# A change to a kernel

A Trainium2 kernel in raw Bass. Each change is traced through the code before it is run; then its result is given, and at the end why.

## The inputs

From the reference program:

~~~python
D_MODEL = 1024
BATCH = 1
SEQ = 256
DEPTH = 1
HG_HEADS = 4
HG_HEAD_K = 128
HG_HEAD_V = 128
HG_KEY = HG_HEADS * HG_HEAD_K
HG_VAL = HG_HEADS * HG_HEAD_V
GLA_HEADS = 4
GLA_HEAD_K = 64
GLA_HEAD_V = 128
GLA_KEY = GLA_HEADS * GLA_HEAD_K
GLA_VAL = GLA_HEADS * GLA_HEAD_V
GLA_GATE_RANK = 16
GLA_GATE_NORMALIZER = 16.0
MIX_WIDTH = HG_VAL + GLA_VAL
IN_SPLITS = (HG_KEY, HG_KEY, HG_VAL, HG_VAL, GLA_KEY, GLA_KEY, GLA_VAL, GLA_GATE_RANK, GLA_VAL)
IN_WIDTH = sum(IN_SPLITS)
CHUNK = 64
PEER_HEADS = 8
PEER_N_KEYS = 128
PEER_N_EXPERTS = PEER_N_KEYS * PEER_N_KEYS
PEER_QUERY_DIM = 256
PEER_HALF = PEER_QUERY_DIM // 2
PEER_TOPK = 16
PEER_BLOCK = 128
EPS = 1e-6
N_BRANCH = 4
BRANCH_W = D_MODEL // 2
DN_HEADS = 4
DN_DK = BRANCH_W // DN_HEADS
DN_DV = BRANCH_W // DN_HEADS
DN_CHUNK = 64
CONV_W = 4
GM_GROUPS = 4
GM_CH = BRANCH_W // GM_GROUPS
GM_CHUNK = 128
SW_HEADS = 8
SW_KV_HEADS = 2
SW_HD = BRANCH_W // SW_HEADS
SW_WINDOW = 128
SW_BLOCK = 128
MEM_LEN = 256
def setup_inputs(seed=0):
    out = dict(first_inputs(seed))
    for name, value in second_inputs(seed + 1).items():
        if name != "x":
            out[name + "_2"] = value
    return out
def setup_inputs(seed=0):
    import zlib
    import numpy as np
    out = dict(_drawn_inputs(seed))
    spreads = {}
    factors = {'hg_lower_logits': 4.292,
     'hg_norm_g': 3.03,
     'gla_norm_g': 2.877,
     'norm_mem_2': 6.334,
     'sinks_2': 120.897,
     'dn_norm_2': 4.532,
     'gm_norm_2': 8.0,
     'spatial_b_2': 5.462,
     'norm2_g': 2.878}
    for name, (base, spread) in spreads.items():
        noise = np.random.default_rng([zlib.crc32(name.encode()), seed]).standard_normal(out[name].shape)
        drawn = base * np.exp(spread * noise) if base else spread * noise
        out[name] = __import__('jax').numpy.asarray(drawn.astype(out[name].dtype))
    for name, factor in factors.items():
        out[name] = (out[name] * factor).astype(out[name].dtype)
    return out
~~~

## The kernel

This version passes the check below. Parts that the changes do not touch are left out, as marked.

~~~python
import concourse.bass as bass
from concourse import mybir
from contextlib import ExitStack
F32 = mybir.dt.float32
F32R = mybir.dt.float32r
U32 = mybir.dt.uint32
I32 = mybir.dt.int32
U8 = mybir.dt.uint8
ALU = mybir.AluOpType
ACT = mybir.ActivationFunctionType
AX = mybir.AxisListType
P = 128
D = 1024
T = 256
NT = T // P
KC = D // P
HALF = KC // 2
EPS = 1e-6
TILE = 512
# ... lines 20 to 23 left out
NF = 6
# ... lines 25 to 27 left out
PH = 8
HP = 2 * PH
NKEY = 128
TOP = 16
SLOTS = PH * TOP
NEG = -3.0e38
UNITS = NT * PH // 2
# ... lines 35 to 42 stand in the diff
MEM_STEPS = 48
WQ_HOMES = 3
DNQ, DNK, DNV, DNZ, DNBA, GMU, GMV, GMZ, SWQ, SWKV, SWZ, XMQ, XMZ, GATES = (
# ... lines 46 to 49 left out
SH, SHD = 8, 64
XH = 4
HEAD = 128
# ... lines 53 to 58 left out
SW_BANKS = ((4, 5), (2, 3, 6, 7))
# ... lines 60 to 63 left out
PIECES = PIECES1 + [f"{name}{s}" for name in ("dnq", "dnk", "dnv", "dnz", "gmu", "gmv", "gmz", "swq") for s in range(2)] + ["swkv"]
PIECES += [f"{name}{s}" for name in ("swz", "xmq", "xmz") for s in range(2)]
PIECES += [f"gate{_n}{_h}{_s}" for _n in range(2) for _h in range(2) for _s in range(2)]
# ... lines 67 to 72 stand in the diff
    shape[dim] = n
    return a.broadcast_to(shape)
def head_rows(h):
    if h < 4:
        return h, slice(0, P)
    g = h - 4
    return 4 + g // 2, slice(64 * (g % 2), 64 * (g % 2) + 64)
PLACE = [0, 1, 4, 5, 2, 6, 3, 7]
def build(nc, t, out):
    ctx = ExitStack()
    with ctx:
        def sb(name, shape, dt=F32):
            return ctx.enter_context(nc.sbuf_tensor(name, shape, dt))
        def sem(name):
            return ctx.enter_context(nc.semaphore(name))
# ... lines 88 to 90 left out
        resid = sb("resid", [P, NT, D])
# ... lines 92 to 98 left out
        mhalf = sb("mhalf", [P, 16])
# ... lines 100 to 109 left out
        ps = ctx.enter_context(nc.psum_tensor("ps", [P, 8, TILE], F32))
# ... lines 111 to 167 left out
        mixT = take1(KC, T)
# ... lines 169 to 178 left out
        x0_then_norm_f_loaded = sem("x0_then_norm_f_loaded")
# ... lines 180 to 184 left out
        tile_loaded = [sem(f"tile_loaded{i}") for i in range(2)]
# ... lines 186 to 190 left out
        sumsq_done = sem("sumsq_done")
        rstd_done = sem("rstd_done")
        scaled_done = sem("scaled_done")
# ... lines 194 to 214 left out
        orstd_done = sem("orstd_done")
        mixed_done = sem("mixed_done")
        wout_done = sem("wout_done")
# ... lines 218 to 224 stand in the diff
        soft_done = sem("soft_done")
        dot_done = sem("dot_done")
        diag_done = sem("diag_done")
        v_done = sem("v_done")
        hq0a_then_mkv_moved = sem("hq0a_then_mkv_moved")
        peer_out = sem("peer_out")
# ... lines 231 to 235 left out
        piece_no = {name: k for k, name in enumerate(pieces)}
        loaded_pieces = [name for name in pieces if name[:2] != "up"]
        load_no = {name: k for k, name in enumerate(loaded_pieces)}
        raw2, hi2, lo2 = (v[:].rearrange("p s a n -> p s (a n)") for v in (raw, hi, lo))
        def piece_slot(name):
            k = piece_no[name]
# ... lines 242 to 245 left out
        def piece_loads(name):
            k, s = load_no[name], raw_slot(name)
            return 16 * (k // 2 + 1 if k < NP1 else loads_p[s] + (k - NP1) // 2 + 1)
# ... lines 249 to 273 left out
        scaled_p = takeP(NT, D)
# ... lines 275 to 294 left out
        dots = takeP(NT, SLOTS)
        gel = takeP(NT, SLOTS)
        wcol = takeP(NT, SLOTS)
        diag = takeP(DIAGS, P)
        gain_row = cross.rearrange("p h i -> p (h i)")
# ... lines 300 to 308 left out
        row_home["mixT"] = mixT.rearrange("p c t -> p (c t)")
        row_home["memT"] = memT.rearrange("p c t -> p (c t)")
        row_home["ring0"], row_home["ring1"] = ring_half[0], ring_half[1]
        row_home["mkv"] = sqtmp.rearrange("p n d -> p (n d)")
# ... lines 313 to 332 stand in the diff
            return a.rearrange("p (b two m) -> p b two m", two=2, m=m)[:, :, 1, :]
        def kept_until(n, tau):
            return 4 + NT * (n - 1) + tau + 1
        quarters = (slice(0, P // 2), slice(P // 2, P))
# ... lines 337 to 342 left out
        hn_ps = [ps[:, 6:8, :].rearrange("p b n -> p (b n)"), ps[:, 0:2, :].rearrange("p b n -> p (b n)")]
        take2 = arena(big[:], NKEY * T)
        u1 = take2(3108)
        u2 = take2(2048)
# ... lines 347 to 358 left out
        prob = take2(3072)
        probT = take2(3072)
        xmz = take2(NT, TILE)
        rows = take2(656)
        window = take2(2, P)
        gm_gain, dn_gain = rows[:, 0:TILE], rows[:, TILE:TILE + P]
        a_log, dt_bias, sinks = rows[:, 640:644], rows[:, 644:648], rows[:, 648:656]
        scaled2 = u1[:, 0:2048].rearrange("p (n d) -> p n d", n=NT)
# ... lines 367 to 373 stand in the diff
        rep = u3.rearrange("p (a h m) -> p a h m", a=3, h=TH)
        a3 = arena(u3, 3072)
# ... lines 376 to 387 left out
        baT = prob[0:2 * DH, 2048:2048 + T]
        wsT = probT[:, 0:4 * P].rearrange("p (g q) -> p g q", g=4)
# ... lines 390 to 398 left out
        meansq_f, mean_f, rstd_f = (take_small(NT) for _ in range(3))
        meansq_x, mean_x, rstd_x = (take_small(NT) for _ in range(3))
# ... lines 401 to 422 left out
        hg_then_mean_done = sem("hg_then_mean_done")
# ... lines 424 to 426 left out
        piece_hi = sem("piece_hi")
        piece_lo = sem("piece_lo")
# ... lines 429 to 498 left out
        hq0a_then_dnq0a_hi = sem("hq0a_then_dnq0a_hi")
# ... lines 500 to 530 left out
        def _(sp):
            for n, loaded in enumerate((x0_then_norm_f_loaded, x1_then_out_stored)):
                sp.dma_start(resid[:, n], t["x"][0, n * P:(n + 1) * P, :]).then_inc(loaded, 16)
            sp.dma_start(raw2[:, 0, 0:D], t["pieces"][0][:, 0:D]).then_inc(hq0a_then_mkv_moved, 16)
            sp.dma_start(raw2[:, 0, D:2 * D], t["pieces"][0][:, D:2 * D]).then_inc(tile_loaded[0], 16)
            def load_piece(k):
                slot = raw_slot(loaded_pieces[k])
                if k == NP1 or k == NP1 + 1:
                    sp.wait_ge(v_done, home_free(f"ring{slot}"))
                elif k >= 2:
                    sp.wait_ge(piece_lo, piece_no[loaded_pieces[k - 2]] + 1)
                sp.dma_start(raw2[:, slot], t["pieces"][k]).then_inc(tile_loaded[slot], 16)
            w_mem = t["w_mem_kv_2"].rearrange("(c p) n -> p c n", p=P)
            for k in range(1, NP1):
                if loaded_pieces[k] == "wo11":
                    sp.wait_ge(mem_T, 4)
                    sp.wait_ge(cols_then_mem_loaded, 64)
                    sp.dma_start(mixT, w_mem[:, :, T:2 * T]).then_inc(cols_then_mem_loaded, 16)
# ... lines 549 to 551 left out
                    sp.dma_start(gF, w_mem[:, 0:NF, 0:T]).then_inc(cols_then_mem_loaded, 16)
                    sp.dma_start(index_work.rearrange("p (c a) b -> p c (a b)", c=2), w_mem[:, NF:KC, 0:T]).then_inc(cols_then_mem_loaded, 16)
                if loaded_pieces[k] == "hgate0":
# ... lines 555 to 561 stand in the diff
                if i == 2:
                    sp.wait_ge(wout_done, 4)
                elif i >= WQ_HOMES:
                    sp.wait_ge(*query_used(i - WQ_HOMES))
                src = t["peer_w_q"][:, i * T:(i + 1) * T].rearrange("(c p) n -> p c n", p=P)
                sp.dma_start(wq_view(i), src).then_inc(query_then_mv_loaded[i % WQ_HOMES], 16)
            for k in range(2):
                sp.wait_ge(*query_used(PH - 2 + k))
# ... lines 570 to 579 stand in the diff
            sp.wait_ge(v_done, home_free("mixT"))
            sp.dma_start(wsT, t["spatial_w_t"].rearrange("p (g q) -> p g q", g=4)).then_inc(rows_loaded, 16)
            for k in range(NP1 + 2, len(loaded_pieces)):
# ... lines 583 to 596 left out
            sp.wait_ge(piece_lo, piece_no["up01"] + 1)
            sp.dma_start(norm_post, t["norm_post_2"][0].partition_broadcast(P)).then_inc(rows_loaded, 16)
# ... lines 599 to 604 left out
        def _(pool):
            steps = [0]
            def link(ins):
                steps[0] += 1
                ins.then_inc(pool_step, 1)
                pool.wait_ge(pool_step, steps[0])
# ... lines 611 to 615 left out
            pool.memset(mhalf[:], -0.5).then_inc(pool_step, 1)
# ... lines 617 to 625 left out
            for n in range(NT):
                pool.wait_ge(sumsq_done, 1 + n)
                rsqrt(rstd[:, n:n + 1], mean[:, n:n + 1], sumsq[:, n:n + 1], D, mhalf[:, 0:1]).then_inc(rstd_done, 1)
            for l in range(LEVELS):
# ... lines 630 to 637 left out
                pool.tensor_tensor(d[:, :, 1, :], c[:, :, 1, :], mid, ALU.subtract)
                pool.tensor_tensor(d[:, :, 0, :], mid, c[:, :, 0, :], ALU.subtract).then_inc(lvl_exponent, 1)
                if l == 4:
                    pool.wait_ge(sumsq_done, 4)
                    rsqrt(rstd_m, mean_m, sumsq_m, D, mhalf[:, 0:NT]).then_inc(rstd_done, 1)
            pool.wait_ge(lvl_scaled, LEVELS - 1)
            last = cum[:, :, P - 1:P].broadcast_to([P, NF, P])
            pool.tensor_tensor(dec[:, 1, :, 0:P], last, cum[:, :, 0:P], ALU.subtract).then_inc(lvl_exponent, 1)
            for n in range(NT):
                pool.wait_ge(osum_done, n + 1)
                rsqrt(rstd_o[:, n], mean_o[:, n], sumsq_o[:, n], P, mhalf[:, 0:HEADS1]).then_inc(orstd_done, 1)
            for n in range(NT):
                pool.wait_ge(sumsq_done, 5 + n)
                rsqrt(rstd_h[:, n:n + 1], mean_h[:, n:n + 1], sumsq_h[:, n:n + 1], D, mhalf[:, 0:1]).then_inc(rstd_done, 1)
            mv_used = (group_done, group_no["mv1"] + 1)
# ... lines 653 to 674 stand in the diff
            pool.wait_ge(gmv_sq, 2)
            rsqrt(rstd_v, mean_v, sumsq_v, TILE, mhalf[:, 0:NT]).then_inc(gmv_rstd, 1)
            for n in range(NT):
                pool.wait_ge(dosum_done, n + 1)
                rsqrt(rstd_a[:, n], mean_a[:, n], sumsq_a[:, n], HEAD, mhalf[:, 0:DH]).then_inc(dors_done, 1)
            for n in range(NT):
                pool.wait_ge(sumsq_done, 10 + n + 1)
                link(pool.tensor_scalar(mean_p[:, n:n + 1], meansq_p[:, 0, n:n + 1], EPS, None, ALU.add))
            for n in range(NT):
                pool.wait_ge(sumsq_done, 10 + NT + n + 1)
                link(pool.tensor_tensor(mean_p[:, n:n + 1], mean_p[:, n:n + 1], meansq_p[:, 1, n:n + 1], ALU.add))
                pool.tensor_tensor(rstd_p[:, n:n + 1], mean_p[:, n:n + 1], mhalf[:, 0:1], ALU.pow).then_inc(rstd_done, 1)
        @block.scalar
        def _(act):
            steps = [0]
            def link(ins):
                steps[0] += 1
                ins.then_inc(act_step, 1)
                act.wait_ge(act_step, steps[0])
            act.dma_start(cols[:], t["cols"]).then_inc(cols_then_mem_loaded, 16)
            act.dma_start(gate_up.rearrange("p a n -> p (a n)"), t["gla_w_gate_up"][0]).then_inc(params_loaded, 16)
            act.dma_start(gnorm[:, 0], t["hg_norm_g"][0].partition_broadcast(P)).then_inc(params_loaded, 16)
            act.dma_start(gnorm[:, 1], t["gla_norm_g"][0].partition_broadcast(P)).then_inc(params_loaded, 16)
            for n, loaded in enumerate((x0_then_norm_f_loaded, x1_then_out_stored)):
                act.wait_ge(loaded, 16)
                act.activation(sqtmp[:, n], resid[:, n], ACT.Square, accum_out=sumsq[:, n:n + 1]).then_inc(sumsq_done, 1)
# ... lines 701 to 709 left out
            def copy_hi_T(n_before, gcol, chunks=range(KC)):
                for c in chunks:
                    act.wait_ge(transposed, n_before + c // 2 + 1)
                    src = ps[:, 4 + c // 2, (c % 2) * T:(c % 2 + 1) * T]
                    act.activation(xh[:, c], src, ACT.Copy, scale=cols[:, gcol + c:gcol + c + 1]).then_inc(actT_done[0], 1)
            def copy_hi_tiles(n_before, *names):
                for n in range(NT):
                    for half in range(2):
                        act.wait_ge(transposed, n_before + 2 * n + half + 1)
                        act.activation(xh[:, 4 * half:4 * half + 4, n * P:(n + 1) * P], ps[:, 4 + 2 * n + half, :].rearrange("p (c t) -> p c t", c=4), ACT.Copy).then_inc(actT_done[0], 1)
# ... lines 720 to 722 left out
            def piece_split_hi(name):
# ... lines 724 to 726 left out
                else:
                    act.wait_ge(tile_loaded[raw_slot(name)], piece_loads(name))
                if k == NP1 or k == NP1 + 1:
                    act.wait_ge(v_done, home_free(f"ring{2 + piece_slot(name)}"))
                elif k >= 2:
                    act.wait_ge(*piece_used(next_piece(name, -2)))
                act.activation(part_of(hi2, name), raw_piece(name), ACT.Copy).then_inc(piece_hi, 1)
# ... lines 734 to 736 left out
            act.activation(hi2[:, 0, 0:D], raw2[:, 0, 0:D], ACT.Copy).then_inc(hq0a_then_dnq0a_hi, 1)
            act.wait_ge(cols_then_mem_loaded, 16)
            copy_hi_T(0, C_N1, range(HALF))
            act.wait_ge(tile_loaded[0], 16)
            act.activation(hi2[:, 0, D:2 * D], raw2[:, 0, D:2 * D], ACT.Copy).then_inc(piece_hi, 1)
# ... lines 742 to 763 left out
            act.activation(glowT[0:RANK], ps[0:RANK, gbank("glow"), 0:T], ACT.Copy).then_inc(group_out, 1)
# ... lines 765 to 788 left out
            for l in range(1, LEVELS):
                level_decay(l)
                if l == 3:
                    act.wait_ge(cols_then_mem_loaded, 32)
                    for n in range(NT):
                        act.activation(sqtmp[:, n], memtok[:, n], ACT.Square, accum_out=sumsq_m[:, n:n + 1]).then_inc(sumsq_done, 1)
                if l == 4:
                    act.wait_ge(rstd_done, 3)
                    act.wait_ge(sumsq_done, 4)
                    for n in range(NT):
                        act.activation(memtok[:, n], memtok[:, n], ACT.Copy, scale=rstd_m[:, n:n + 1]).then_inc(mem_scaled, 1)
# ... lines 800 to 807 left out
            for c in range(KC):
                act.wait_ge(mem_T, c // 2 + 1)
                act.activation(memT[:, c], ps[:, c // 2, (c % 2) * T:(c % 2 + 1) * T], ACT.Copy, scale=cols[:, C_MEM + c:C_MEM + c + 1]).then_inc(memT_done, 1)
            act.wait_ge(lvl_scores, 2 * (LEVELS + 1) + 1)
            act.activation(cross.rearrange("p h i -> p (h i)"), ps[:, 6:8, :].rearrange("p b n -> p (b n)"), ACT.Copy).then_inc(cross_out, 1)
            for n in range(NT):
                act.wait_ge(o_done, n + 1)
                act.activation(sqtmp[:, n], ps[:, 4 + 2 * n:6 + 2 * n, :].rearrange("p b n -> p (b n)"), ACT.Square).then_inc(osq_done, 1)
# ... lines 816 to 818 left out
            for n in range(NT):
                act.wait_ge(h_done, 3 + n)
                act.activation(vtok[:, n], resid[:, n], ACT.Square, accum_out=sumsq_h[:, n:n + 1]).then_inc(sumsq_done, 1)
            copy_out_T(8, actT, C_N2)
            def out_scores(i):
                act.wait_ge(sub_done, i + 1)
                act.activation(ssb[:, :, 2 * i:2 * i + 2].rearrange("p n a j -> p n (a j)"), ps[:, 2, :].rearrange("p (n m) -> p n m", n=NT), ACT.Copy).then_inc(sub_out, 1)
            def out_query(i):
                out_group(f"wq{i // 2}{i % 2}", feat(qT[:, 2 * i:2 * i + 2]), ACT.Copy)
            def out_memory(g):
                k = ("mk0", "mk1", "mv0", "mv1").index(g)
                out_group(g, mkv_new.rearrange("p a n -> p (a n)")[:, k * TILE:(k + 1) * TILE], ACT.Copy)
            def exponentials(u):
                n, r = unit_of(u)
                act.wait_ge(soft_in, u + 1)
                for h in range(2 * r, 2 * r + 2):
# ... lines 835 to 852 stand in the diff
                if i == 3:
                    exponentials(0)
                if i >= 3:
                    out_scores(i - 1)
                elif i < 2:
# ... lines 858 to 861 left out
            for b in range(BATCHES):
                weigh(b)
                if b == 4:
                    out_memory("mk1")
                if b == 6:
# ... lines 867 to 885 stand in the diff
            copy_hi_T(12, C_PRE)
            def from2(g):
# ... lines 888 to 894 left out
            for k, name in enumerate(("dnq", "dnk", "dnv")):
                for a in range(2):
                    f = 4 * k + 2 * a
                    act.activation(convin[:, f:f + 2, CONV - 1:], from2(f"{name}{a}").rearrange("p (f t) -> p f t", f=2), ACT.Copy).then_inc(g2_out, 1)
                    split_2nd_after(f"{name}{a}")
            act.wait_ge(ba_split, 3)
            act.activation(baT, ps[0:2 * DH, 7, 0:T], ACT.Copy).then_inc(ba_split, 1)
# ... lines 902 to 907 left out
            act.activation(flat(sqk), flat(convT[:, 0:2 * DH]), ACT.Square).then_inc(dnsilu_done, 1)
# ... lines 909 to 914 left out
            act.activation(flat(ba), ps[:, g2_bank["ba"], 0:2 * TH], ACT.Copy).then_inc(g2_out, 1)
# ... lines 916 to 934 left out
            for n in range(NT):
                act.activation(prob[:, n * TILE:(n + 1) * TILE], gv2[:, n], ACT.Square, accum_out=sumsq_v[:, n:n + 1]).then_inc(gmv_sq, 1)
            act.wait_ge(row_mm, 2)
            act.activation(flat(brow), ps[:, 6:8, :].rearrange("p b n -> p (b n)"), ACT.Copy).then_inc(brow_done, 1)
# ... lines 939 to 949 left out
            act.activation(flat(qrow), ps[:, 4:6, :].rearrange("p b n -> p (b n)"), ACT.Copy).then_inc(qrow_done, 1)
# ... lines 951 to 953 left out
            act.activation(flat(X), ps[:, 4:6, :].rearrange("p b n -> p (b n)"), ACT.Copy).then_inc(inverse_out, 1)
            for l in range(1, LEVELS):
                for n in range(NT):
                    act.wait_ge(y_mm, NT * (l - 1) + n + 1)
                    width = P // 4 if l < LEVELS - 1 else P // 2
                    act.activation(Y[:, 4 * n:4 * n + 4, 0:width], ps[:, 4 + n, :].rearrange("p (h c) -> p h c", h=DH)[:, :, 0:width], ACT.Copy).then_inc(y_out, 1)
# ... lines 960 to 966 left out
                if l < LEVELS - 1:
                    act.wait_ge(inverse_transposed, l + 1)
                    act.activation(flat(Z), ps[:, 6:8, :].rearrange("p b n -> p (b n)"), ACT.Copy).then_inc(inverse_out, 1)
# ... lines 970 to 1054 left out
        def _(dve):
            steps = [0]
            def link(ins):
                steps[0] += 1
                ins.then_inc(dve_step, 1)
                dve.wait_ge(dve_step, steps[0])
# ... lines 1061 to 1128 left out
            dve.tensor_scalar(kF[:, 0:4], gF[:, 0:4], -1.0, 1.0, ALU.mult, ALU.add).then_inc(fgate_done, 1)
# ... lines 1130 to 1135 left out
            for f in range(NF):
                for n in range(NT):
                    tok = slice(n * P, n * P + P)
                    dve.tensor_tensor_scan(cum[:, f, tok], ones, gF[:, f, tok], 0.0, ALU.mult, ALU.add).then_inc(cum_done, 1)
# ... lines 1140 to 1185 left out
            for n in range(NT):
                dve.wait_ge(osq_done, n + 1)
                dve.tensor_reduce(sumsq_o[:, n], sqtmp[:, n].rearrange("p (h v) -> p h v", h=HEADS1), AX.X, ALU.add).then_inc(osum_done, 1)
# ... lines 1189 to 1198 left out
            for k in range(4):
                half, n = k // 2, k % 2
                dve.wait_ge(wout_done, k + 1)
                part = resid[:, n, half * TILE:(half + 1) * TILE]
                dve.tensor_tensor(part, part, ps[:, 4 * half + n, :], ALU.add).then_inc(h_done, 1)
            for n in range(NT):
                dve.wait_ge(rstd_done, 4 + n)
# ... lines 1206 to 1212 stand in the diff
            mark(dve.tensor_tensor(hn_ps[0], scaled_p[:, 0], gain_row, ALU.mult))
            def search(u):
                n, r = unit_of(u)
# ... lines 1216 to 1229 left out
                for at, a0, a1, nb in ((0, 0, FULL, TOP), (FULL * TOP, FULL, TOP, 4)):
# ... lines 1231 to 1256 left out
                link(dve.scalar_tensor_tensor(place[:, 0], p4, float(FULL * TOP // 4 - FULL), p16, ALU.subtract, ALU.max))
                link(dve.tensor_scalar(p4, place[:, 0], 4.0, float(FULL * TOP - 4 * FULL), ALU.mult, ALU.add))
                link(dve.scalar_tensor_tensor(p4, place[:, 0], float(TOP), p4, ALU.mult, ALU.min))
                link(dve.tensor_tensor(place[:, 1], p1, p4, ALU.subtract))
                link(dve.tensor_tensor(pick, bcast(place.rearrange("p a k -> p (a k)"), 2, TOP), bcast(iota16, 1, 2 * PICKS), ALU.is_equal))
                by_head = pick.rearrange("p (c k) j -> p c k j", k=TOP)
                link(dve.tensor_tensor(by_head, by_head, bcast(sidxf.rearrange("p a h j -> p (a h) j"), 2, TOP), ALU.mult))
                link(dve.tensor_reduce(key.rearrange("p a k -> p (a k)"), pick, AX.X, ALU.add))
                link(dve.scalar_tensor_tensor(idxf, key[:, 0], float(NKEY), key[:, 1], ALU.mult, ALU.add))
                dve.tensor_copy(idx[:, n, PICKS * r:PICKS * r + PICKS], idxf).then_inc(idx_done, 1)
            def softmax(u):
                n, r = unit_of(u)
                heads = slice(2 * r, 2 * r + 2)
                dve.wait_ge(soft_exp, u + 1)
# ... lines 1271 to 1284 stand in the diff
            for u in range(UNITS):
# ... lines 1286 to 1320 stand in the diff
            for n in range(NT):
                mark(dve.scalar_tensor_tensor(resid[:, n], resid[:, n], rstd_f[:, n:n + 1], norm_f, ALU.mult, ALU.mult))
            dve.wait_ge(ba_split, 1)
            dve.tensor_tensor(ba_lo, ba_w, ba_hi.bitcast(F32), ALU.subtract).then_inc(ba_split, 1)
# ... lines 1325 to 1327 left out
            for k, name in enumerate(("dnq", "dnk", "dnv")):
                dve.wait_ge(g2_out, g2_no[name + "1"] + 1)
                for tap in reversed(range(CONV)):
                    for f in range(4 * k, 4 * k + 4):
# ... lines 1332 to 1335 left out
                        elif tap:
                            mark(dve.scalar_tensor_tensor(convT[:, f], src, w, convT[:, f], ALU.mult, ALU.add))
# ... lines 1338 to 1347 left out
            dve.tensor_tensor(dz, ba[:, :, DH:2 * DH], bcast(dt_bias, 1, NT), ALU.add).then_inc(dinverse_done, 1)
# ... lines 1349 to 1353 left out
            dve.tensor_scalar(rin.rearrange("p n f -> p (n f)"), ps[:, 4, 0:2 * TH], EPS, None, ALU.add).then_inc(rin_done, 1)
# ... lines 1355 to 1367 left out
            dve.tensor_tensor(ekd, gcs[:, 1, 0:DH], gcs[:, 0, 0:DH], ALU.subtract).then_inc(gcs_done, 1)
# ... lines 1369 to 1401 left out
            dve.tensor_tensor(Z, bcast(ident[:], 1, TH), BT, ALU.subtract).then_inc(z0_done, 1)
# ... lines 1403 to 1419 left out
            for l in range(1, LEVELS):
# ... lines 1421 to 1423 left out
                for n in range(NT):
                    part = slice(DH * n, DH * n + DH)
# ... lines 1426 to 1449 left out
            for n in range(NT):
                dve.wait_ge(gm_mm, n + 1)
                for g in range(4):
                    part = gu[:, n, g * P:(g + 1) * P]
# ... lines 1454 to 1467 left out
            for n in range(NT):
                dve.wait_ge(dors_done, n + 1)
                for h in range(DH):
                    part = zdn[:, n, h * P:(h + 1) * P]
# ... lines 1472 to 1475 left out
            for n in range(NT):
# ... lines 1477 to 1479 left out
                banks, per = SW_BANKS[n], SH // len(SW_BANKS[n])
                add = window[:, 1] if n == 0 else window.rearrange("p a j -> p (a j)")
# ... lines 1482 to 1491 left out
            for n in range(NT):
# ... lines 1493 to 1498 left out
                for h in range(SH):
                    part = swz[:, n, h * SHD:(h + 1) * SHD]
# ... lines 1501 to 1520 left out
            for n in range(NT):
                dve.wait_ge(xo_mm, n + 1)
                for h in range(XH):
                    part = xmz[:, n, h * HEAD:(h + 1) * HEAD]
# ... lines 1525 to 1564 left out
        def _(pe):
            def keep_busy(bank, count):
                for _ in range(count):
                    pe.matmul(ps[:, bank, 0:P], ident[:], ident[:], start=True, stop=True)
# ... lines 1569 to 1657 left out
            def token_pieces(name):
                banks = [bank_for(f"{name}{n}") for n in range(NT)]
# ... lines 1660 to 1674 left out
            def diagonal_scores(q, k):
                for tau in range(NT):
                    tok = slice(tau * P, tau * P + P)
                    for h in range(HEADS1):
                        f, rows = head_rows(h)
                        ins = pe.matmul(ps[:, 4 + 2 * tau + PLACE[h] // 4, (PLACE[h] % 4) * P:(PLACE[h] % 4 + 1) * P], k[rows, f, tok], q[rows, f, tok], start=True, stop=True)
                    ins.then_inc(lvl_scores, 1)
            def level_scores(n, q, k):
                m = 1 << (n - 1)
                for tau in range(NT):
                    pe.wait_ge(lvl_kept, 2 * tau + 2 if n == 1 else kept_until(n - 1, tau))
                    tok = slice(tau * P, tau * P + P)
                    for h in range(HEADS1):
                        f, rows = head_rows(h)
# ... lines 1689 to 1701 left out
            for l in range(LEVELS):
                if l < 4:
                    name = LEVEL_PIECES1[l]
                    if name[-1] == "0":
                        banks = [bank_for(f"{name[:-1]}{n}") for n in range(NT)]
# ... lines 1707 to 1716 left out
            for h in range(HEADS1):
                f, rows = head_rows(h)
# ... lines 1719 to 1764 left out
            for n in range(NT):
                pe.wait_ge(scaled_done, 2 + n + 1)
                for c in range(KC):
                    ins = pe.transpose(ps[:, 4 + c // 2, (c % 2) * T + n * P:(c % 2) * T + (n + 1) * P], scaled_p[:, n, c * P:(c + 1) * P], ident[:])
# ... lines 1769 to 1775 left out
            def key_scores(i):
# ... lines 1777 to 1780 left out
                    for a in range(2):
                        ins = pe.matmul(ps[:, 2, (2 * n + a) * P:(2 * n + a + 1) * P], qT[:, 2 * i + a, n * P:(n + 1) * P], keysT[:, 2 * i + a], start=True, stop=True)
# ... lines 1783 to 1789 stand in the diff
                                        start=(s == 0), stop=(s == SLOTS - 1))
                ins.then_inc(v_done, 1)
            for i in range(PH):
# ... lines 1793 to 1798 left out
                elif i > 2:
# ... lines 1800 to 1802 left out
            for b in range(BATCHES):
                weighted_rows(b)
                if b == 2:
# ... lines 1806 to 1812 stand in the diff
                feature_pieces(name)
            pe.wait_ge(ba_split, 2)
# ... lines 1815 to 1879 left out
            for l in range(1, LEVELS):
# ... lines 1881 to 1920 left out
                else:
                    if piece[-1] == "0":
                        banks = [bank_for(f"{piece[:-1]}{n}") for n in range(NT)]
# ... lines 1924 to 1932 left out
            def early_gate(name):
                tile, half = name[:-1], int(name[-1])
                banks = [bank_for(f"{tile}{n}") if half == 0 else ps[:, g2_bank[f"{tile}{n}"], :] for n in range(NT)]
# ... lines 1936 to 1967 left out
            for n in range(NT):
                banks, per = SW_BANKS[n], SH // len(SW_BANKS[n])
# ... lines 1970 to 2026 left out
            banks = [bank_for(f"gate20{n}") for n in range(NT)]
# ... lines 2028 to 2070 left out
def layout(inputs):
# ... lines 2072 to 2098 left out
    def piece(name):
        w = whole.get(name)
        if w is None:
# ... lines 2102 to 2105 left out
            else:
                rows = w.shape[0] // 2
# ... lines 2108 to 2133 left out
~~~

## The check

Each version is built for the chip and then run in the instruction-level simulator with its race detector on. The run must end, and the outputs must be finite and agree with the reference within bounds. A version can fail by a data race, a semaphore race, a deadlock, NaN or inf, wrong values, a read of memory that it has not written, or a refusal by the build. The simulator fills memory that was never written with NaN and refuses most reads of bytes that still belong to an earlier tile.

## Change 1, to the kernel above

~~~diff
--- before.py
+++ after.py
@@ -35,8 +35,10 @@
 PICKS = 2 * TOP
 BATCH = 4
 ROWS = NT * SLOTS
-BATCHES = ROWS // BATCH
-UNIT_BATCHES = PICKS // BATCH
+BATCH_ENDS = [*range(BATCH, ROWS - BATCH + 1, BATCH), ROWS - 2, ROWS - 1, ROWS]
+BATCHES = len(BATCH_ENDS)
+BATCHES_0 = SLOTS // BATCH
+SPLIT_BATCH = SLOTS // BATCH * NT - 2
 DIAGS = 2 * BATCH
 FULL = 4
 CAND = FULL * TOP + (TOP - FULL) * 4
@@ -67,6 +69,10 @@
 for _n in range(NBR):
     PIECES += [f"gate{2 + _n // 2}{_n % 2}{_s}" for _s in range(2)] + [f"up{_n}{_s}" for _s in range(2)]
 PIECES += [f"out{_h}{_s}" for _h in range(2) for _s in range(2)]
+def batch_of(k):
+    return next(b for b, end in enumerate(BATCH_ENDS) if k < end)
+def rows_of(b):
+    return range(BATCH_ENDS[b - 1] if b else 0, BATCH_ENDS[b])
 def bcast(ap, dim, n):
     a = ap.unsqueeze(dim)
     shape = list(a.shape)
@@ -218,7 +224,7 @@
         h_done = sem("h_done")
         sub_done = sem("sub_done")
         sub_out = sem("sub_out")
-        gain_loaded = sem("gain_loaded")
+        gain_loaded_then_used = sem("gain_loaded_then_used")
         idx_done = sem("idx_done")
         soft_in = sem("soft_in")
         soft_exp = sem("soft_exp")
@@ -313,20 +319,20 @@
         FIRST_ROW = {"early0": 0, "early1": 0, "early2": 0, "early3": 0, "ring3": 4, "ring4": 5, "ring5": 6, "ring2": 7,
                      "actT": 8, "query0": 9, "query1": 10, "keys": 11, "mixT": 24, "memT": 40, "ring0": 40, "ring1": 41, "mkv": 48}
         LAST_ROWS = 32
-        KEPT_FREE = ("ring0", "ring1", "ring2", "ring4", "query0", "query1", "mixT")
+        KEPT_FREE = ("ring0", "ring1", "ring2", "ring4", "mixT")
         home_of, rows_in = [], {name: [] for name in row_home}
         for k in range(ROWS):
             open_ = [name for name in row_home if k >= FIRST_ROW[name] and not (k >= ROWS - LAST_ROWS and name in KEPT_FREE)]
             fresh = [name for name in open_ if not rows_in[name]]
             name = fresh[0] if fresh else min(open_, key=lambda m: rows_in[m][-1])
-            assert fresh or rows_in[name][-1] // BATCH < k // BATCH
+            assert fresh or batch_of(rows_in[name][-1]) < batch_of(k)
             home_of.append(name)
             rows_in[name].append(k)
         row_loaded = {name: sem(f"row_{name}_loaded") for name in row_home}
         def row_count(k):
             return 16 * (rows_in[home_of[k]].index(k) + 1)
         def home_free(name):
-            return rows_in[name][-1] // BATCH + 1
+            return batch_of(rows_in[name][-1]) + 1
         def unit_of(u):
             return u // (PH // 2), u % (PH // 2)
         def later_half(a, m):
@@ -367,7 +373,7 @@
         convin = u1.rearrange("p (f t) -> p f t", f=3 * DH)
         a1 = arena(u1, 3108)
         LT, AQ, BT = a1(TH, P), a1(TH, P), a1(TH, P)
-        norm_f = u2[:, 0:D]
+        norm_f = gain_row
         sqk = u2.rearrange("p (f t) -> p f t", f=2 * DH)
         a2 = arena(u2, 2048)
         X, Z = a2(TH, P), a2(TH, P)
@@ -555,7 +561,7 @@
                     sp.dma_start(memtok, t["mem_2"].rearrange("b (n p) d -> p (b n) d", p=P)).then_inc(cols_then_mem_loaded, 16)
             sp.wait_ge(transposed, 8)
             sp.wait_ge(cols_then_mem_loaded, 80)
-            sp.dma_start(gain_row, t["norm2_row"].partition_broadcast(P)).then_inc(gain_loaded, 16)
+            sp.dma_start(gain_row, t["norm2_row"].partition_broadcast(P)).then_inc(gain_loaded_then_used, 16)
             sp.dma_start(keysT.rearrange("p a n -> p (a n)"), t["sub_keys_t"]).then_inc(cols_then_mem_loaded, 16)
             sp.wait_ge(piece_lo, NP1)
             for i in range(PH):
@@ -570,10 +576,9 @@
                 sp.dma_start(ring_half[k].rearrange("p (c n) -> p c n", c=HALF), w_mem[:, HALF * k:HALF * (k + 1), TILE:2 * TILE]).then_inc(query_then_mv_loaded[k], 16)
             sp.wait_ge(group_out, group_no["mv1"] + 1)
             sp.dma_start(t["mkv_keep"], mkv_new.rearrange("p a n -> p (a n)")).then_inc(hq0a_then_mkv_moved, 16)
+            sp.wait_ge(gain_loaded_then_used, 17)
+            sp.dma_start(norm_f, t["norm_f_g"].partition_broadcast(P)).then_inc(x0_then_norm_f_loaded, 16)
             load_piece(NP1)
-            sp.wait_ge(v_done, home_free("query0"))
-            sp.wait_ge(v_done, home_free("query1"))
-            sp.dma_start(norm_f, t["norm_f_g"].partition_broadcast(P)).then_inc(x0_then_norm_f_loaded, 16)
             load_piece(NP1 + 1)
             sp.dma_start(rows, t["rows"].partition_broadcast(P)).then_inc(rows_loaded, 16)
             sp.dma_start(ba_w, t["w_in_2"][:, DNBA:DNBA + 2 * DH].rearrange("(c p) n -> p c n", p=P)).then_inc(rows_loaded, 16)
@@ -653,22 +658,25 @@
             home_ready = {"ring3": (wout_done, 4), "ring4": (wout_done, 4), "ring5": (wout_done, 4), "ring2": query_used(5),
                           "actT": query_used(PH - 1), "query0": (sub_done, PH), "query1": (sub_done, PH), "keys": (sub_done, PH),
                           "mixT": (group_done, group_no["mk1"] + 1), "memT": mv_used, "ring0": mv_used, "ring1": mv_used, "mkv": (hq0a_then_mkv_moved, 32)}
+            def inverse_rms(n):
+                one = slice(n, n + 1)
+                pool.wait_ge(hg_then_mean_done, 2 * n + 2)
+                pool.tensor_tensor(rstd_x[:, one], mean_x[:, one], mhalf[:, 0:1], ALU.pow).then_inc(rstd_done, 1)
             for k in range(ROWS):
                 n, s = k // SLOTS, k % SLOTS
+                if k == PICKS * (UNITS - 2):
+                    inverse_rms(0)
                 if k % PICKS == 0:
                     pool.wait_ge(idx_done, k // PICKS + 1)
                 name = home_of[k]
                 earlier = [m for m in rows_in[name] if m < k]
                 if earlier:
-                    pool.wait_ge(v_done, earlier[-1] // BATCH + 1)
+                    pool.wait_ge(v_done, batch_of(earlier[-1]) + 1)
                 elif name in home_ready:
                     pool.wait_ge(*home_ready[name])
                 pool.indirect_dma_start(out=row_home[name], out_offset=None, in_=t["uv"],
                                         in_offset=bass.IndirectOffsetOnAxis(ap=idx[:, n, s:s + 1], axis=0)).then_inc(row_loaded[name], 16)
-            for n in range(NT):
-                one = slice(n, n + 1)
-                pool.wait_ge(hg_then_mean_done, NT + n + 1)
-                pool.tensor_tensor(rstd_x[:, one], mean_x[:, one], mhalf[:, 0:1], ALU.pow).then_inc(rstd_done, 1)
+            inverse_rms(1)
             pool.tensor_tensor(rstd_f, mean_f, mhalf[:, 0:NT], ALU.pow).then_inc(rstd_done, 1)
             pool.wait_ge(rin_done, 1)
             pool.tensor_tensor(rr.rearrange("p n f -> p (n f)"), rin.rearrange("p n f -> p (n f)"), mhalf[:], ALU.pow).then_inc(rr_done, 1)
@@ -835,18 +843,26 @@
                     ins = act.activation(ex[:, n, h], best[:, n, h], ACT.Exp, bias=ntop[:, n, h:h + 1], accum_out=esum[:, n, h:h + 1])
                 ins.then_inc(soft_exp, 1)
             def weigh(b):
-                n, first = BATCH * b // SLOTS, BATCH * b % SLOTS
+                rows = rows_of(b)
+                n, slots = rows[0] // SLOTS, range(rows[0] % SLOTS, rows[-1] % SLOTS + 1)
+                now = slice(slots[0], slots[-1] + 1)
                 act.wait_ge(dot_done, b + 1)
-                link(act.activation(gel[:, n, first:first + BATCH], dots[:, n, first:first + BATCH], ACT.Gelu))
-                act.wait_ge(soft_done, b // UNIT_BATCHES + 1)
-                for s in range(first, first + BATCH):
+                link(act.activation(gel[:, n, now], dots[:, n, now], ACT.Gelu))
+                act.wait_ge(soft_done, rows[0] // PICKS + 1)
+                for s in slots:
                     ins = act.activation(wcol[:, n, s:s + 1], gel[:, n, s:s + 1], ACT.Copy, scale=gsoft[:, n, s:s + 1])
                 link(ins)
-                if b >= 2:
-                    act.wait_ge(v_done, b - 1)
-                for s in range(first, first + BATCH):
+                if rows[-1] >= DIAGS:
+                    act.wait_ge(v_done, batch_of(rows[-1] - DIAGS) + 1)
+                for s in slots:
                     ins = act.activation(diag[:, s % DIAGS], ident[:], ACT.Copy, scale=wcol[:, n, s:s + 1])
                 ins.then_inc(diag_done, 1)
+            def squares(n):
+                unread = [ps[:, b:b + 2, :].rearrange("p b n -> p (b n)") for b in (2 - 2 * n, 4 + 2 * n)]
+                act.wait_ge(peer_out, 2 * n + 2)
+                act.activation(unread[0], resid[:, n], ACT.Square, scale=D ** -0.5, accum_out=meansq_f[:, n:n + 1]).then_inc(sumsq_done, 1)
+                act.wait_ge(hg_then_mean_done, 2 * n + 1)
+                act.activation(unread[1], scaled2[:, n], ACT.Square, scale=D ** -0.5, accum_out=meansq_x[:, n:n + 1]).then_inc(sumsq_done, 1)
             out_memory("mk0")
             for i in range(PH):
                 out_query(i)
@@ -867,19 +883,17 @@
                     out_memory("mv0")
                 if b == 8:
                     out_memory("mv1")
-                u = b // UNIT_BATCHES
-                if b % UNIT_BATCHES == UNIT_BATCHES - 1 and u + 2 < UNITS:
+                u = rows_of(b)[-1] // PICKS
+                if rows_of(b)[-1] % PICKS == PICKS - 1 and u + 2 < UNITS:
                     exponentials(u + 2)
-            act.wait_ge(v_done, home_free("ring2"))
-            act.wait_ge(tile_loaded[0], piece_loads("dnq0"))
-            act.activation(hi2[:, 0, 0:D], raw2[:, 0, 0:D], ACT.Copy).then_inc(hq0a_then_dnq0a_hi, 1)
-            act.activation(hi2[:, 0, D:2 * D], raw2[:, 0, D:2 * D], ACT.Copy).then_inc(piece_hi, 1)
-            for n in range(NT):
-                act.wait_ge(peer_out, 2 * n + 2)
-                act.activation(probT[:, 512 + n * D:512 + (n + 1) * D], resid[:, n], ACT.Square, scale=D ** -0.5, accum_out=meansq_f[:, n:n + 1]).then_inc(sumsq_done, 1)
-            for n in range(NT):
-                act.wait_ge(hg_then_mean_done, n + 1)
-                act.activation(prob[:, n * D:(n + 1) * D], scaled2[:, n], ACT.Square, scale=D ** -0.5, accum_out=meansq_x[:, n:n + 1]).then_inc(sumsq_done, 1)
+                if b == BATCHES_0 + 4:
+                    squares(0)
+                if b == SPLIT_BATCH - 1:
+                    act.wait_ge(v_done, home_free("ring2"))
+                    act.wait_ge(tile_loaded[0], piece_loads("dnq0"))
+                    act.activation(hi2[:, 0, 0:D], raw2[:, 0, 0:D], ACT.Copy).then_inc(hq0a_then_dnq0a_hi, 1)
+                    act.activation(hi2[:, 0, D:2 * D], raw2[:, 0, D:2 * D], ACT.Copy).then_inc(piece_hi, 1)
+            squares(1)
             piece_split_hi("dnq1")
             act.wait_ge(rows_loaded, 48)
             act.activation(ba_hi, ba_w, ACT.Copy).then_inc(ba_split, 1)
@@ -1206,7 +1220,7 @@
                 dve.tensor_scalar(scaled_p[:, n], resid[:, n], rstd_h[:, n:n + 1], None, ALU.mult).then_inc(scaled_done, 1)
             copy_out_T(8, actT, C_N2)
             iota16 = iota[:, 0:TOP]
-            dve.wait_ge(gain_loaded, 16)
+            dve.wait_ge(gain_loaded_then_used, 16)
             for k in range(2):
                 dve.wait_ge(actT_done[k], 16)
             dve.wait_ge(scaled_done, 4)
@@ -1271,14 +1285,32 @@
                 link(dve.reciprocal(einv[:, n, heads], esum[:, n, heads]))
                 dve.tensor_tensor(gsoft[:, n, PICKS * r:PICKS * r + PICKS].rearrange("p (h k) -> p h k", h=2), ex[:, n, heads],
                                   bcast(einv[:, n, heads], 2, TOP), ALU.mult).then_inc(soft_done, 1)
-            def dot_rows(u):
-                for k in range(PICKS * u, PICKS * u + PICKS):
+            def add_peer(n):
+                dve.wait_ge(v_done, (BATCHES_0, BATCHES)[n])
+                for half in range(2):
+                    part = resid[:, n, half * TILE:(half + 1) * TILE]
+                    dve.tensor_tensor(part, part, ps[:, 4 + 2 * n + half, :], ALU.add).then_inc(peer_out, 1)
+            def normed(n):
+                dve.wait_ge(x0_then_norm_f_loaded, 32)
+                dve.wait_ge(peer_out, 2 * n + 2)
+                dve.tensor_tensor(scaled2[:, n], resid[:, n], norm_f, ALU.mult).then_inc(hg_then_mean_done, 1)
+            def mean_square(n):
+                one = slice(n, n + 1)
+                dve.wait_ge(sumsq_done, 7 + 2 * n)
+                link(dve.tensor_scalar(mean_f[:, one], meansq_f[:, one], EPS, None, ALU.add))
+                dve.wait_ge(sumsq_done, 8 + 2 * n)
+                dve.scalar_tensor_tensor(mean_x[:, one], mean_f[:, one], EPS, meansq_x[:, one], ALU.mult, ALU.add).then_inc(hg_then_mean_done, 1)
+            def scale_rows(n):
+                dve.wait_ge(rstd_done, 6 + n)
+                dve.tensor_scalar(scaled2[:, n], scaled2[:, n], rstd_x[:, n:n + 1], None, ALU.mult).then_inc(scaled_done, 1)
+            def dot_rows(first, last):
+                for k in range(first, last):
                     n, s = k // SLOTS, k % SLOTS
                     row = row_home[home_of[k]][:, 0:D]
                     dve.wait_ge(row_loaded[home_of[k]], row_count(k))
                     ins = dve.tensor_tensor_reduce(out=row, in0=row, in1=hn_ps[n], scale=1.0, scalar=0.0, op0=ALU.mult, op1=ALU.add,
                                                    accum_out=dots[:, n, s:s + 1])
-                    if k % BATCH == BATCH - 1:
+                    if k + 1 in BATCH_ENDS:
                         ins.then_inc(dot_done, 1)
             search(0)
             search(1)
@@ -1286,35 +1318,31 @@
                 softmax(u)
                 if u == UNITS // 2:
                     dve.wait_ge(group_out, group_no["wq31"] + 1)
-                    link(dve.tensor_tensor(hn_ps[1], scaled_p[:, 1], gain_row, ALU.mult))
-                dot_rows(u)
+                    dve.tensor_tensor(hn_ps[1], scaled_p[:, 1], gain_row, ALU.mult).then_inc(gain_loaded_then_used, 1)
+                    dve.wait_ge(gain_loaded_then_used, 17)
+                if u == UNITS // 2:
+                    dot_rows(PICKS * u, PICKS * u + TOP)
+                    add_peer(0)
+                    normed(0)
+                    dot_rows(PICKS * u + TOP, PICKS * u + PICKS)
+                    mean_square(0)
+                elif u < UNITS - 1:
+                    dot_rows(PICKS * u, PICKS * u + PICKS)
+                else:
+                    scale_rows(0)
+                    dot_rows(PICKS * u, ROWS - 6)
+                    dve.wait_ge(v_done, home_free("ring4"))
+                    dve.wait_ge(hq0a_then_dnq0a_hi, 2)
+                    dve.tensor_tensor(lo2[:, 0, 0:D], raw2[:, 0, 0:D], hi2[:, 0, 0:D].bitcast(F32), ALU.subtract)
+                    dve.wait_ge(piece_hi, piece_no["dnq0"] + 1)
+                    dve.tensor_tensor(lo2[:, 0, D:2 * D], raw2[:, 0, D:2 * D], hi2[:, 0, D:2 * D].bitcast(F32), ALU.subtract).then_inc(piece_lo, 1)
+                    dot_rows(ROWS - 6, ROWS)
                 if u + 2 < UNITS:
                     search(u + 2)
-            dve.wait_ge(v_done, home_free("ring4"))
-            dve.wait_ge(hq0a_then_dnq0a_hi, 2)
-            dve.tensor_tensor(lo2[:, 0, 0:D], raw2[:, 0, 0:D], hi2[:, 0, 0:D].bitcast(F32), ALU.subtract)
-            for n in range(NT):
-                dve.wait_ge(v_done, BATCHES // NT * (n + 1))
-                for half in range(2):
-                    part = resid[:, n, half * TILE:(half + 1) * TILE]
-                    dve.tensor_tensor(part, part, ps[:, 4 + 2 * n + half, :], ALU.add).then_inc(peer_out, 1)
-            dve.wait_ge(x0_then_norm_f_loaded, 32)
-            for n in range(NT):
-                dve.wait_ge(peer_out, 2 * n + 2)
-                dve.tensor_tensor(scaled2[:, n], resid[:, n], norm_f, ALU.mult).then_inc(hg_then_mean_done, 1)
-            dve.wait_ge(sumsq_done, 8)
-            link(dve.tensor_scalar(mean_f, meansq_f, EPS, None, ALU.add))
-            dve.wait_ge(hg_then_mean_done, NT)
-            for n in range(NT):
-                one = slice(n, n + 1)
-                dve.wait_ge(sumsq_done, 8 + n + 1)
-                dve.scalar_tensor_tensor(mean_x[:, one], mean_f[:, one], EPS, meansq_x[:, one], ALU.mult, ALU.add).then_inc(hg_then_mean_done, 1)
-            for n in range(NT):
-                one = slice(n, n + 1)
-                dve.wait_ge(rstd_done, 6 + n)
-                dve.tensor_scalar(scaled2[:, n], scaled2[:, n], rstd_x[:, one], None, ALU.mult).then_inc(scaled_done, 1)
-            dve.wait_ge(piece_hi, piece_no["dnq0"] + 1)
-            dve.tensor_tensor(lo2[:, 0, D:2 * D], raw2[:, 0, D:2 * D], hi2[:, 0, D:2 * D].bitcast(F32), ALU.subtract).then_inc(piece_lo, 1)
+            add_peer(1)
+            normed(1)
+            mean_square(1)
+            scale_rows(1)
             copy_lo_T(16, C_PRE)
             piece_split_lo("dnq1")
             dve.wait_ge(rstd_done, 8)
@@ -1783,7 +1811,7 @@
                 ins.then_inc(sub_done, 1)
             def weighted_rows(b):
                 pe.wait_ge(diag_done, b + 1)
-                for k in range(BATCH * b, BATCH * b + BATCH):
+                for k in rows_of(b):
                     n, s = k // SLOTS, k % SLOTS
                     for half in range(2):
                         ins = pe.matmul(ps[:, 4 + 2 * n + half, :], diag[:, s % DIAGS], row_home[home_of[k]][:, D + half * TILE:D + (half + 1) * TILE],
@@ -1806,7 +1834,7 @@
                     memory(25, 28)
                 if 3 <= b < 8:
                     memory(4 * b + 16, 4 * b + 20)
-            keep_busy(3, 22)
+            keep_busy(3, 20)
             pe.wait_ge(peer_out, 4)
             transpose_by_tile(scaled2, lambda n: pe.wait_ge(scaled_done, 4 + n + 1), (0, 0, 3))
             for name in ("dnq", "dnk", "dnv"):
~~~

### Trace

1. The hunks, in order.
- Constants: `BATCH_ENDS` replaces uniform batches. ROWS=256, so the ends are 4..252 (63 entries), then 254, 255, 256. BATCHES=66, BATCHES_0=32, SPLIT_BATCH=62.
- `batch_of` and `rows_of` helpers.
- Semaphore `gain_loaded` becomes `gain_loaded_then_used`.
- `KEPT_FREE` drops query0 and query1; `home_free` uses `batch_of`.
- `norm_f` moves from `u2[:, 0:D]` to `gain_row`.
- SP: the norm_f load waits for 17 and no longer for the query homes.
- Pool: `inverse_rms(0)` runs at k=192, `inverse_rms(1)` after the rows.
- ACT: `weigh` takes variable batches; `squares(n)` writes PSUM banks 2-2n.. and 4+2n.. instead of `prob`/`probT`; the dnq0 hi split moves to b=61.
- DVE: `add_peer`, `normed`, `mean_square`, `scale_rows` become per token tile, and tile 0's go into the row loop, tile 1's after it; the dnq0 lo split moves to row 250.
- PE: `weighted_rows` uses `rows_of`; `keep_busy(3, 20)`.

2. Batches. b=0 is rows 0..3, b=31 is 124..127, b=61 is 244..247, b=62 is 248..251, b=63 is 252..253, b=64 is 254, b=65 is 255. No batch crosses row 128, so `n` is single-valued. Diag reuse: b=2 waits `batch_of(11-8)+1` = 1; b=62 waits `batch_of(243)+1` = 61, and slots 0..3 last held rows 240..243 (batch 60); b=65 waits 62 for row 247. All are exact. Dot increments on `k + 1 in BATCH_ENDS` give 66, which matches `weigh(65)` and `add_peer(1)` at v_done 66.

3. Could the home assert fail at the small tail batches? Seventeen homes less five leave twelve for the last 32 rows. Least-recent choice separates reuses by about twelve rows, more than any batch. It holds.

4. `gain_loaded_then_used`: the DMA adds 16, and DVE waits 16 before it can add 1. Only both reach 17, so no other increment can meet either wait. DVE's `tensor_tensor(hn_ps[1], scaled_p[:, 1], gain_row, ...)` is the last printed read of the gain before SP overwrites it. `cross` flattens to 8*128=1024=D, so the shape fits. `normed` waits `x0_then_norm_f_loaded` 32 before reading it.

5. Does the new order deadlock? At u=4 DVE issues rows 128..143 (dot_done 36), waits v_done 32 (dots up to 127 suffice), and normed(0) waits for norm_f, which SP issues after 17. Rows 144..159 give dot_done 40. ACT needs 37 for weigh(36), then squares(0), whose waits peer_out 2 and hg 1 are already met. mean_square(0) takes sumsq_done 7 and 8. Pool at k=192 waits hg 2, which needs rows up to 159 only. At row 250 DVE waits two hi splits; ACT makes them after weigh(61), needing dot_done 62, i.e. rows up to 247. ring2 and ring4 last hold rows below 224, so v_done 56 at most. No cycle.

6. Counts. sumsq_done stands at 6 before, then 7, 8, 9, 10; Pool's later `10 + n + 1` still fits. hg_then_mean_done: normed(0)=1, mean_square(0)=2, normed(1)=3, mean_square(1)=4; ACT waits 1 and 3, Pool 2 and 4. rstd_done: 5 before, then 6, 7, 8. scaled_done: 4 before; scale_rows(0) makes 5, scale_rows(1) makes 6.

7. Is scaled2[:, 0] = `u1[:, 0:1024]` a row home still in use at u=4? The arena lines for the homes are left out, so this cannot be settled. The same holds for where `rows` and `ba_w` fall now that the query-home waits are gone. No finding is taken from either.

8. PSUM for squares(0). Banks 2,3: the last printed PE work there is scores and memory groups, ended by b=8 or earlier; at b=36 PE writes 6,7 and DVE reads hn_ps[1] in 0,1. Banks 4,5: DVE's add_peer(0) read them before peer_out 2, which precedes hg 1. The later `keep_busy(3, 20)` follows diag_done 66, behind DVE's wait on sumsq_done 7. Ordered. An fp32 ScalarE write to PSUM is legal per the Trainium skill's PSUM page.

9. PSUM for squares(1). `unread` is banks 0,1 and banks 6,7. ACT waits peer_out 4, squares resid into 0,1, waits hg 3, then squares scaled2[:, 1] into 6,7. Which PE instruction next touches 6,7?
- PE runs `pe.wait_ge(peer_out, 4)` and then `transpose_by_tile(scaled2, lambda n: pe.wait_ge(scaled_done, 4 + n + 1), (0, 0, 3))`. The helper's body is left out, but its result is read by `copy_hi_T(12, C_PRE)`, from `ps[:, 4 + c // 2, (c % 2) * T:(c % 2 + 1) * T]`. T=256 columns cover both token tiles, so tile 0's chunks 4..7 must land in banks 6 and 7.
- Tile 0's wait is scaled_done 5. Before the change DVE made 5 only after sumsq_done 10, after every square. Now `scale_rows(0)` makes it at the start of u=7, before row 224 is dotted.

10. Does anything else hold PE back? After peer_out 4, tile 0's wait is already met. PE may transpose tile 0 into banks 4..7 at once. Meanwhile ACT, released by the same peer_out 4, still has to do its 1024-element square into 0,1, then the one into 6,7 after normed(1). Only tile 1's wait, scaled_done 6, lies behind squares(1), through sumsq_done 10, mean_square(1), inverse_rms(1) and scale_rows(1). If the helper calls its wait per tile, as the `lambda n` form shows, tile 0 has no edge to ACT's write.

11. Consequence. PE writes tile 0's chunks in banks 6,7 while ACT writes squares over both whole banks. Nothing orders the two. The Trainium skill's PSUM page says that two engines on one bank and quadrant at once are not arbitrated and raise a collision. If they do not coincide, ACT's later square replaces transposed data that copy_hi_T reads. For the alternative, a helper that waits for both tiles first would close this; the hidden body leaves that open, though the per-tile name and argument speak against it.

12. The remaining split: DVE's lo write into slot 0 follows home_free ring4, both hi parts are waited for, and the one piece_lo increment comes on the second half. Sound.

13. Weighing: counts, batches and liveness close. The fault met first is the unordered pair in banks 6,7: `squares(1)` on ACT against tile 0's transposes on PE, exposed by scaled_done 5 arriving early. It stands on every schedule as a missing edge, subject to the hidden helper. The forecast is a data race in PSUM.

Verdict before the run: it fails with a data race (chance of passing: 23 in 100).

### Result

The version failed with a data race.

~~~text
PsumBankConflict: PSUM bank conflict (core 0): PE WRITE(ps) and the earlier Activation WRITE(ps) both use PSUM bank 6, partitions 0-31, and nothing orders them: the earlier instruction is Activation instruction #710 and engine PE is only synchronized with Activation instructions through #708.
Prior Instruction I-2539 : ACT Activation wait:S[hg_then_mean_done]>=3 out=[dt.float32@ps_set+3072:[[4096, 128], [1, 1024]], dt.float32@small_set+133:[[512, 128], [1, 1]]] in=[dt.float32@big_set+1024:[[32768, 128], [1, 1024]], 0, 0.03125, 0] func=ActivationFunctionType.Square  update:S[sumsq_done]++1
Current Instruction I-6678 :  PE Matmult out=[dt.float32@ps_set+3072:[[4096, 128], [1, 128]]] in=[dt.float32@ident_set:[[128, 128], [1, 128]], dt.float32@big_set+512:[[32768, 128], [1, 128]]] start_tensor_calc=True stop_tensor_calc=True is_transpose=True tile_size=(128, 128) tile_position=(0, 0) 
~~~

## Trying a fix

Steps 9 to 11 found this fault. Activation #710 waits hg_then_mean_done 3 and is the second square of squares(1), into ps+3072, bank 6. PE, synchronized through #708, transposes tile 0 there. PE needs sumsq_done 10 before any transpose.

~~~diff
--- before.py
+++ after.py
@@ -1837,4 +1837,5 @@
             keep_busy(3, 20)
             pe.wait_ge(peer_out, 4)
+            pe.wait_ge(sumsq_done, 10)
             transpose_by_tile(scaled2, lambda n: pe.wait_ge(scaled_done, 4 + n + 1), (0, 0, 3))
             for name in ("dnq", "dnk", "dnv"):
~~~

The tenth sumsq_done increment comes from the second square of squares(1), so PE touches banks 4 to 7 only after it. That square needs peer_out 4 and hg_then_mean_done 3, both free of the transposes, so no cycle arises. Later printed uses of sumsq_done start at 11 and come after the transposes. The left-out homes under scaled2, rows and ba_w could still hide a second fault, but the run already passed their first use. Chance of passing: 86 in 100.

The patched version passed the check.

The run confirms that the patch cures the pair in the simulator; the patched version was not run on a chip. It gives up the overlap of tile 0's transposes with `squares(1)`. "before any transpose" asks too much: only those into banks 6 and 7 conflict, so scratch in a place that is free at that time would also do. The forecast's "already passed their first use" goes beyond the message, which shows `scaled2` in use but places no use of `rows` or `ba_w`.

## Why change 1 failed

The deciding rule is the message's, and the Trainium skill's PSUM page gives the same one for the chip: collisions are not arbitrated and data is lost.

The old code was protected twice: its squares went to `prob` and `probT` in SBUF, and both scalings followed `sumsq_done` 10.

A chip would be exposed (not run): even without overlap in time, a late square would overwrite transposed data.

The trace in hindsight. Steps 9 and 10 decided it, and they hold. Recounted and agreeing: 66 batches, `v_done` 61 and 62 for the diag waits, twelve homes left, `sumsq_done` 7 to 10.

Step 10 rested on the left-out body of `transpose_by_tile`; the first result settles that a tile 0 transpose is not held behind the square. Step 8's claim about earlier work in banks 2 and 3 rested partly on left-out lines, and step 7 left open the row homes under `scaled2` and where `rows` and `ba_w` fall. The patched version keeps these and ran clean in the simulator.

To carry over. When scratch output moves from SBUF into PSUM banks and one tile is signalled earlier than before, check for each such bank that the next engine's first access to it is ordered after the scratch write, by the wait for that tile or by another wait. An order that holds only for the last tile is not enough if an earlier tile uses the same bank.
